# A change to a kernel

A Trainium2 kernel in raw Bass. Each change is traced through the code before it is run; then its result is given, and at the end why.

## The inputs

From the reference program:

~~~python
D_MODEL = 1024
BATCH = 1
SEQ = 512
DEPTH = 1
N_HEADS = 8
HEAD_DIM = 64
V_DIM = 2 * HEAD_DIM
ROPE_THETA = 10000.0
Q_BLOCK = 128
SSM_GROUP = 16
SSM_GROUPS = 32
SSM_WIDTH = SSM_GROUP * SSM_GROUPS
SSM_STATE = 64
DT_MIN = 0.001
DT_MAX = 0.1
D_FF = 2816
CONV_WIDTH = 3
EPS = 1e-6
QK_COLS = N_HEADS * 2 * HEAD_DIM
V_COLS = N_HEADS * V_DIM
GATE_COLS = 2 * D_MODEL
IN_COLS = 2 * QK_COLS + V_COLS + SSM_WIDTH + GATE_COLS
N_ATTN_HEADS = 8
ATTN_WIDTH = N_ATTN_HEADS * HEAD_DIM
DILATED_PATTERNS = ((128, 1), (512, 4), (2048, 16))
SPAN = 128
MAX_DILATION = 16
PAD_MULT = MAX_DILATION * SPAN
LRU_WIDTH = D_MODEL // 2
N_LRU_BLOCKS = 8
LRU_BLOCK = LRU_WIDTH // N_LRU_BLOCKS
CONV_WIDTH_2 = 4
LRU_C = 8.0
MIX_WIDTH = ATTN_WIDTH + LRU_WIDTH
IN_WIDTH = 3 * ATTN_WIDTH + 2 * LRU_WIDTH
D_FF_2 = 4 * D_MODEL
NORM_EPS = 1e-6
_drawn_inputs = setup_inputs
def setup_inputs(seed=0):
    out = dict(first_inputs(seed))
    for name, value in second_inputs(seed + 1).items():
        if name != "x":
            out[name + "_2"] = value
    return out
def setup_inputs(seed=0):
    import zlib
    import numpy as np
    out = dict(_drawn_inputs(seed))
    spreads = {}
    factors = {'q_norm_gain': 4.401,
     'k_norm_gain': 5.575,
     'lambda_q1': 64.0,
     'subln_gain': 3.762,
     'ssm_a_re': 64.0,
     'ssm_a_im': 32.296,
     'ssm_log_dt': 34.336,
     'ssm_b_re': 45.744,
     'ssm_b_im': 46.008,
     'ssm_c_re': 45.88,
     'ssm_c_im': 45.752,
     'b_glu': 49.986,
     'norm2_gain': 3.644,
     'conv_b': 3.052,
     'b_rgate_2': 64.0,
     'b_igate_2': 64.0,
     'mix_norm_pre_2': 7.285,
     'mix_norm_post_2': 8.0,
     'mlp_norm_pre_2': 8.0,
     'mlp_norm_post_2': 8.0,
     'conv_b_2': 8.0}
    for name, (base, spread) in spreads.items():
        noise = np.random.default_rng([zlib.crc32(name.encode()), seed]).standard_normal(out[name].shape)
        drawn = base * np.exp(spread * noise) if base else spread * noise
        out[name] = __import__('jax').numpy.asarray(drawn.astype(out[name].dtype))
    for name, factor in factors.items():
        out[name] = (out[name] * factor).astype(out[name].dtype)
    return out
~~~

## The kernel

This version passes the check below. Parts that the changes do not touch are left out, as marked.

~~~python
from contextlib import ExitStack
import concourse.bass as bass
from concourse import mybir
P = 128
T = 512
D = 1024
KT = D // P
HEADS = 8
QB = T // P
FF1 = 2816 // P
FF2 = 4096 // P
SSM_T = 512 // P
# ... lines 13 to 16 left out
STEP = 8
NCH = T // STEP
GRP = 16
EPS = 1e-6
LAM_INIT = 0.8 - 0.6
TWO_PI = 6.283185307179586
# ... lines 23 to 28 stand in the diff
def adds_until(n):
    return FIRST_ADDS + sum(KT - 1 if i in SPLIT_SUMS else KT - 2 for i in range(2, n))
SMALL = 221312
F32 = mybir.dt.float32
# ... lines 33 to 79 left out
UNITS = unit_order()
UNIT = {name: n for n, name in enumerate(UNITS)}
TILE = {}
TILES_AFTER = []
# ... lines 84 to 90 left out
        TILE[_n] = _o
        _o += 1
    TILES_AFTER.append(_o)
SPLIT = {}
# ... lines 95 to 97 left out
    SPLIT[_n] = _o
# ... lines 99 to 147 left out
def build(nc, weights, x_dram, consts, rope, masks, params, ssm_b, ssm_c, lru_w, out):
    with ExitStack() as ctx:
        def sb(name, shape, dt=F32, scope=ctx):
            return scope.enter_context(nc.sbuf_tensor(name, shape, dt))
        def sem(name):
            return ctx.enter_context(nc.semaphore(name))
        w_raw = sb("w_raw", [P, RING, KT, P])
        w_hi = sb("w_hi", [P, RING, KT, P], F32R)
        w_lo = sb("w_lo", [P, RING, KT, P], F32R)
        x_hi = sb("x_hi", [P, KT, T], F32R)
        x_lo = sb("x_lo", [P, KT, T], F32R)
# ... lines 159 to 162 left out
        nrm, sqr = pairs[:, 0:2], pairs[:, 2:4]
        rstd = sb("rstd", [P, T])
# ... lines 165 to 172 left out
        cst, msk, prm, lam_t, lcf, soft, blocks, gain_swapped = small()
# ... lines 174 to 215 left out
        acc = sb("acc", [P, KT, T])
        with ExitStack() as s:
            mx2_hi = sb("mx2_hi", [P, KT, T], F32R, scope=s)
            mx2_lo = sb("mx2_lo", [P, KT, T], F32R, scope=s)
# ... lines 220 to 228 left out
        ra, ii = acc[:, 0:4], acc[:, 4:8]
        pr2 = prob2[:, 0:4].rearrange("p (n c) t -> p n c t", c=2)
        pt2 = [a.rearrange("p c (b q) -> p c b q", q=P) for a in (prob2[:, 4:6], acc[:, 4:6])]
        with ExitStack() as s:
            act2_hi = sb("act2_hi", [P, 2, CHUNK, T], F32R, scope=s)
# ... lines 234 to 239 stand in the diff
        u_rows = pairs[:].rearrange("p a t -> p (a t)").rearrange("p (g c) -> p g c", c=NCH)
        mag_t = gates[:, 6:8, :].rearrange("p a t -> p (a t)").rearrange("p (n c) -> p n c", c=NCH)
        b_lane = hid[:, 4:6, :]
# ... lines 243 to 264 left out
        def o_half(h, low):
            slot = o_slots[2 * h + low]
# ... lines 267 to 273 left out
        pg = [psum(f"pg{b}", [P, T]) for b in range(2)]
        px, py = psum("px", [P, T]), psum("py", [P, T])
        ps = [psum(f"ps{b}", [P, 2, T]) for b in range(2)]
        w_landed = [sem(f"w_landed{s}") for s in range(RING)]
        hi_done = sem("hi_done")
        lo_in = [sem(f"lo_in{s}") for s in range(RING)]
        tile_done = sem("tile_done")
        pg_free = [sem(f"pg_free{b}") for b in range(2)]
        px_full, px_free = sem("px_full"), sem("px_free")
        py_full, py_free = sem("py_full"), sem("py_free")
        ps_full, ps_free = sem("ps_full"), [sem(f"ps_free{b}") for b in range(2)]
        src_done, xhi_done, xlo_done = sem("src_done"), sem("xhi_done"), sem("xlo_done")
        x_landed = [sem(f"x_landed{n}") for n in range(4)]
        m_landed = sem("m_landed")
        c_landed, p_landed, s_landed, r_landed, l_landed, x2_landed = (
            sem(n) for n in ("c_landed", "p_landed", "s_landed", "r_landed", "l_landed", "x2_landed"))
        stored = sem("stored")
        sum_high, sum_low = sem("sum_high"), sem("sum_low")
        sq_done, sq_read, rstd_ready = sem("sq_done"), sem("sq_read"), sem("rstd_ready")
        mid_full, mid_read, mid_sq, mid_add, mid_scaled = (
            sem(n) for n in ("mid_full", "mid_read", "mid_sq", "mid_add", "mid_scaled"))
        lane_act, lane_dve, lam_dve = sem("lane_act"), sem("lane_dve"), sem("lam_dve")
        e_made, g_made, scanned, states, toep_zero, kt_made = (
            sem(n) for n in ("e_made", "g_made", "scanned", "states", "toep_zero", "kt_made"))
        u_out, u_in, k_out, k_in = (sem(n) for n in ("u_out", "u_in", "k_out", "k_in"))
        swapped = [sem("swapped_k"), sem("swapped_q")]
        ones_made, lo_first, hi_second = sem("ones_made"), sem("lo_first"), sem("hi_second")
        sums_low, blocks_made = [sem("k_low"), sem("q_low"), sem("o_low")], sem("blocks_made")
        gelu_done, gate_done = sem("gelu_done"), sem("gate_done")
        act_c, dve_c = sem("act_c"), sem("dve_c")
        roped, maxed, combed, o_sq, o_done = (sem(n) for n in ("roped", "maxed", "combed", "o_sq", "o_done"))
        rs_k, rs_q, rs_o = sem("rs_k"), sem("rs_q"), sem("rs_o")
        cnv_act, silu_done, res_done = sem("cnv_act"), sem("silu_done"), sem("res_done")
        fin_mul, fin_pe, fin_act, fin_pool, fin_done = (sem(n) for n in ("fin_mul", "fin_pe", "fin_act", "fin_pool", "fin_done"))
        half_sum, half_ln = sem("half_sum"), sem("half_ln")
        xc_act, xc_done, la_done, tt_dve, tt_act, lru_h = (sem(n) for n in ("xc_act", "xc_done", "la_done", "tt_dve", "tt_act", "lru_h"))
        pv2_hi, cnv_done, gelu2_done, acc_done = sem("pv2_hi"), sem("cnv_done"), sem("gelu2_done"), sem("acc_done")
# ... lines 311 to 313 left out
        mult = cst[:, C_MULT:C_MULT + T]
# ... lines 315 to 323 left out
        def lows(u):
            return 16 * (u // RING + (u % RING > 0))
        def evacuated(eng, name):
            eng.wait_ge(pg_free[TILE[name] % 2], TILE[name] // 2 + 1)
        def px_read(eng, name):
            eng.wait_ge(px_free, XUSE[name] + 1)
# ... lines 330 to 332 left out
            eng.wait_ge(ps_free[SUSE[name] % 2], SUSE[name] // 2 + 1)
        def ps_ready(eng, name):
            eng.wait_ge(ps_full, SUSE[name] + 1)
# ... lines 336 to 342 stand in the diff
        fin_banks = [four, [last_bank[0], last_bank[1], four[0], four[1]]]
        block = ctx.enter_context(nc.Block())
        @block.sync
        def _(sp):
            for n in range(4):
                sp.dma_start(hid[:, 2 * n:2 * n + 2], x_dram[:, 2 * n:2 * n + 2]).then_inc(x_landed[n], 16)
            def weights_to(u):
                sp.dma_start(w_raw[:, u], weights[u].rearrange("p (k m) -> p k m", k=KT)).then_inc(w_landed[u], 16)
# ... lines 351 to 359 left out
            def next_weights(u):
                if u == RING:
                    sp.wait_ge(lo_first, 1)
                else:
                    sp.wait_ge(lo_in[u % RING], lows(u - RING))
                sp.dma_start(w_raw[:, u % RING], weights[u].rearrange("p (k m) -> p k m", k=KT))\
                    .then_inc(w_landed[u % RING], 16)
# ... lines 367 to 386 left out
            def weights_range(first, end):
# ... lines 388 to 390 left out
                with sp.Fori(inner, outer) as r:
                    for s in range(RING):
                        sp.wait_ge(lo_in[s], r * 16 if s > 0 else r * 16 - 16)
                        sp.dma_start(w_raw[:, s], weights[r * RING + s].rearrange("p (k m) -> p k m", k=KT))\
                            .then_inc(w_landed[s], 16)
# ... lines 396 to 412 left out
            for half, cols in enumerate(halves):
                for k in FIN_ORDER:
                    if k < ON_PE:
                        sp.wait_ge(fin_act, ON_PE * half + k + 1)
                    elif k < ON_PE + ON_POOL:
# ... lines 418 to 420 left out
                    sp.dma_start(out[:, k, cols], hid[:, k, cols]).then_inc(stored, 16)
            sp.wait_ge(stored, 16 * 2 * KT)
        @block.gpsimd
# ... lines 424 to 448 stand in the diff
                    pool.wait_ge(fin_mul, KT * half + FIN_ORDER.index(k) + 1)
                    pool.tensor_tensor(hid[:, k, cols], hid[:, k, cols], acc[:, k, cols], ALU.add).then_inc(fin_pool, 1)
        @block.tensor
        def _(pe):
            def tile(u, o, xh, xl, first_split=None, ks=range(KT), off=0, ahead_of=None):
                s, bank = u % RING, pg[o % 2]
                if u == 0:
                    pe.wait_ge(lo_first, 1)
                else:
                    pe.wait_ge(lo_in[s], lows(u))
                if o >= 2:
                    pe.wait_ge(pg_free[o % 2], o // 2)
                ks = list(ks)
                for n, k in enumerate(ks):
                    if ahead_of is not None:
                        ahead_of(k)
                    if first_split is not None:
                        pe.wait_ge(xlo_done, first_split + n + 1)
                    wh, wl = w_hi[:, s, off + k, :], w_lo[:, s, off + k, :]
# ... lines 468 to 470 left out
                last.then_inc(tile_done, 1)
            def named(name, xh, xl, **kw):
                tile(UNIT[name], TILE[name], xh, xl, **kw)
            def first_pair():
# ... lines 475 to 477 left out
                for k in range(KT):
                    pe.wait_ge(xlo_done, SPLIT["norm1"] + k + 1)
# ... lines 480 to 482 left out
                    if k == KT - 1:
                        last.then_inc(tile_done, 1)
# ... lines 485 to 488 left out
                    if k == 5:
                        pe.wait_ge(lo_in[1], lows(1))
# ... lines 491 to 496 left out
                last.then_inc(tile_done, 1)
# ... lines 498 to 511 left out
            def statistic(n, between=None):
                x_use(("stat", n))
                if n in SPLIT_SUMS:
                    pe.wait_ge(sum_low, SPLIT_SUMS.index(n) + 1)
                    pe.matmul(px[:], blocks[:, 0], pairs_r[:, 2], start=True, stop=False)
                    pe.matmul(px[:], blocks[:, 0], pairs_r[:, 3], start=False, stop=True).then_inc(px_full, 1)
# ... lines 518 to 522 left out
                pe.wait_ge(sq_done, KT * n)
                pe.matmul(px[:], ones, sqr[:, (KT - 1) % 2], start=False, stop=True).then_inc(px_full, 1)
            pe.wait_ge(ones_made, 1)
            for k in range(FIRST_ON_PE):
                pe.wait_ge(sq_done, k + 1)
# ... lines 528 to 530 left out
            pe.wait_ge(sq_done, KT)
            pe.matmul(px[:], ones_first, sq_first[:, KT - 1], start=False, stop=True).then_inc(px_full, 1)
# ... lines 533 to 535 left out
            pe.matmul(px[:, 0:2], ones, lam_t[:, 0:2], start=True, stop=True).then_inc(px_full, 1)
# ... lines 537 to 654 left out
            for h in range(1, HEADS + 2):
                g = h - 1
                attends = g < HEADS
# ... lines 658 to 712 left out
            def mid_sum(half, part):
                cols = halves[half]
                if part == 0:
                    if half == 0:
                        x_use(("stat", 4))
                        pe.wait_ge(mid_add, 1)
                    else:
                        x_use(("stat4", 1))
                        pe.wait_ge(sq_read, adds_until(4) + KT - 2)
                    pe.matmul(px[:, cols], ones, sq_sum[4][:, cols], start=True, stop=False)
                else:
                    if half == 0:
                        pe.wait_ge(mid_sq, 2)
# ... lines 726 to 733 stand in the diff
            def last_outputs():
                for half, cols in enumerate(halves):
                    for m in (6, 7):
                        s = UNIT[("out2", m)] % RING
                        if half == 0:
                            pe.wait_ge(lo_in[s], lows(UNIT[("out2", m)]))
                            pe.wait_ge(pg_free[TILE[("out2", m)] % 2], TILE[("out2", m)] // 2)
# ... lines 741 to 771 stand in the diff
                    if half == 0:
                        x_use(("half", 0))
                    else:
                        evacuated(pe, ("down2", 3, KT - 2))
                    pe.wait_ge(sq_read, adds_until(6) + KT - 2)
                    pe.matmul(sum_bank[half][:, cols], ones, sq_sum[6][:, cols], start=True, stop=False)
                else:
                    pe.wait_ge(sq_done, KT * 5 + KT + half)
                    pe.matmul(sum_bank[half][:, cols], ones, sqr[:, (KT - 1) % 2, cols], start=False, stop=True)                        .then_inc(half_sum, 1)
            def last_unit(name):
                s = UNIT[name] % RING
                pe.wait_ge(lo_in[s], lows(UNIT[name]))
                pe.wait_ge(pg_free[TILE[name] % 2], TILE[name] // 2)
                for half, cols in enumerate(halves):
                    bank = last_bank[half]
                    for k in range(KT):
                        if half == 1 and k in (2, 4):
                            last_sum(0, k // 2 - 1)
                        wh, wl = w_hi[:, s, k, :], w_lo[:, s, k, :]
                        xh, xl = act2_hi[:, 1, k, cols], act2_lo[:, 1, k, cols]
                        pe.matmul(bank[:, cols], wh, xh, start=k == 0, stop=False)
                        pe.matmul(bank[:, cols], wh, xl, start=False, stop=False)
                        last = pe.matmul(bank[:, cols], wl, xh, start=False, stop=k == KT - 1)
                    last.then_inc(tile_done, 1)
            def ffn(tiles, ups, down, split_in, split_act, hi, lo_, stat_n):
                order = ffn_order(tiles)
# ... lines 798 to 804 stand in the diff
                                named((up, i), XH, XL, first_split=SPLIT[split_in] if first else None,
                                      ahead_of=inside(2) if first and stat_n == 3 else None)
                            if stat_n == 6 and i == KT + 3:
                                statistic(5)
                    else:
                        for m in range(KT):
                            if stat_n == 6 and (kind, c, m) == order[-1] + (KT - 1,):
                                last_unit((down, c, m))
                                continue
                            named((down, c, m), lambda k: hi[:, c % 2, k], lambda k: lo_[:, c % 2, k], ks=range(b - a),
                                  first_split=SPLIT[split_act] + a if m == 0 else None)
            ffn(FF1, ("fgate", "fval"), "down", "norm2", "act", act_hi, act_lo, 3)
            def lru_gate(t):
                for c, (bank, use, full, name) in enumerate(((px, x_use, px_full, "rg"), (py, y_use, py_full, "ig"))):
# ... lines 819 to 899 left out
            def last_pair(k):
                if k >= 4:
                    pe.wait_ge(xlo_done, SPLIT["rec"] + k - 3)
# ... lines 903 to 914 left out
            def product(k, half):
                pe.wait_ge(fin_mul, KT * half + FIN_ORDER.index(k) + 1)
                pe.matmul(fin_banks[half][k][:, halves[half]], ident, acc[:, k, halves[half]], start=False, stop=True).then_inc(fin_pe, 1)
# ... lines 918 to 932 left out
        def _(act):
            sent = {}
            def put(ins, s):
                ins.then_inc(s, 1)
                sent[s.name] = sent.get(s.name, 0) + 1
                return sent[s.name]
            def hi(u):
                if u >= len(UNITS):
# ... lines 941 to 950 stand in the diff
                act.wait_ge(tile_done, TILE[name] + 1)
                return pg[TILE[name] % 2][:]
            def free(ins, name):
                ins.then_inc(pg_free[TILE[name] % 2], 1)
# ... lines 955 to 961 left out
            def square(n, k, src):
                if k >= 2:
                    act.wait_ge(sq_read, adds_until(n) + max(1, k - 2))
                elif n > 1:
                    act.wait_ge(px_full, XUSE[("stat4", 1) if n == 5 else ("stat", n - 1)] + 1)
# ... lines 967 to 972 left out
            def inverse_root(n, dst, power=-0.5):
# ... lines 974 to 976 left out
                act.activation(dst[:], px[:], ACT.Ln, bias=soft[:, 0, 0:1] if n == 1 else cc(C_EPS), scale=1.0 / D).then_inc(px_free, 1)
# ... lines 978 to 985 left out
            act.wait_ge(w_landed[0], 16)
# ... lines 987 to 989 left out
            act.wait_ge(w_landed[1], 16)
# ... lines 991 to 994 left out
            for k in range(KT):
# ... lines 996 to 999 left out
                if k in (1, 3):
                    u = k // 2 + 2
                    act.wait_ge(w_landed[u], 16)
                    act.activation(w_hi[:, u], w_raw[:, u], ACT.Copy)
                if k == 4:
                    act.wait_ge(c_landed, 16)
                    px_ready("lam")
                    act.activation(lam_t[:, 2:4], px[:, 0:2], ACT.Exp).then_inc(px_free, 1)
# ... lines 1008 to 1022 left out
            act.activation(blocks[:, 1], block_ones, ACT.Copy).then_inc(blocks_made, 1)
            def gate(g):
                ahead(("gate", g))
                free(act.activation(gates[:, g], done(("gate", g)), ACT.Sigmoid), ("gate", g))
            for n, g in enumerate(GATES_FIRST):
# ... lines 1028 to 1034 left out
                if n == 4:
                    px_ready("kt")
                    act.activation(rstd[:], px[:], ACT.Copy).then_inc(px_free, 1)
                if n == 10:
                    for half in range(2):
                        use = ("y", half)
                        bank = ps_ready(act, use)
                        for h in range(2):
                            ins = act.activation(y_tok[half].rearrange("p s (w h c) -> p h w s c", h=2, c=GRP)[:, h],
                                                 bank[:, h, :].rearrange("p (w s c) -> p w s c", s=STEP, c=GRP), ACT.Copy)
                        ins.then_inc(ps_free[SUSE[use] % 2], 1)
                if n == 11:
                    for half in range(2):
                        use = ("yt", half)
                        bank = ps_ready(act, use)
                        for t in range(2):
                            ins = act.activation(y5[:, 2 * half + t].rearrange("p (c s) -> p s c", s=STEP),
                                                 bank[:].rearrange("p a t -> p (a t)").rearrange("p (s a c) -> p a s c", s=STEP, c=NCH)[:, t],
                                                 ACT.Gelu_apprx_tanh)
                        ins.then_inc(ps_free[SUSE[use] % 2], 1)
# ... lines 1055 to 1059 left out
            def exps(use, dst, w, i, negmax, sums):
                act.wait_ge(maxed, EXPS[use] + 1)
                bank = ps_ready(act, use)
                for c in range(2):
                    kw = {"accum_out": sums[:, i % 2, 2 + c:3 + c]} if sums is not None else {}
                    ins = act.activation(dst[:, c, 0:w], bank[:, c, 0:w], ACT.Exp, bias=negmax[:, i % 2, c:c + 1], **kw)
                    ins.then_inc(ps_free[SUSE[use] % 2] if c else act_c, 1)
# ... lines 1067 to 1070 left out
            def turned(h, i):
                w = P * (i + 1)
                bank = ps_ready(act, ("t", h, i))
                act.activation(pt[:, 0:i + 1, P * i:w], bank[:, 0, 0:w].rearrange("p (j q) -> p j q", q=P), ACT.Copy)\
                    .then_inc(ps_free[SUSE[("t", h, i)] % 2], 1)
            def kq_out(h, name, n, gain):
                a = done((name, h))
                if h > 0:
                    act.wait_ge(roped, 2 * h - 1 + n)
                act.activation(sq_hi[n], a, ACT.Square)
                free(act.activation(kq_raw[:, n], a, ACT.Copy), (name, h))
            def head_root(use, n, eps, scale, ready):
                if use[0] == "ssq_o":
                    py_ready(use)
                    act.activation(kq_rs[:, n], py[:], ACT.Ln, bias=cc(eps), scale=scale).then_inc(py_free, 1)
                    py_read(act, use)
                else:
                    px_ready(use)
                    act.activation(kq_rs[:, n], px[:], ACT.Ln, bias=cc(eps), scale=scale).then_inc(px_free, 1)
                    px_read(act, use)
                put(act.activation(kq_rs[:, n], kq_rs[:, n], ACT.Exp, scale=-0.5), ready)
            def glu(m):
                if m % 2 == 0:
                    ahead(("glu", m // 2))
# ... lines 1095 to 1101 stand in the diff
            ahead(("v", 0))
            free(act.activation(v_raw[:], done(("v", 0)), ACT.Copy), ("v", 0))
            for m in range(SSM_T):
                glu(m)
            ln_and_exp()
            ahead(("q", 0))
            for m in range(SSM_T):
                split_hi("s", m, s_hi[:, m], y5[:, m])
            kq_out(0, "q", 1, "qg")
            for n in range(4):
                ahead(("ssm", n))
# ... lines 1113 to 1115 left out
            def o_high(h):
                if h == 0:
                    act.wait_ge(roped, 2 * HEADS)
                act.wait_ge(o_done, h + 1)
                put(act.activation(o_half(h, 0), hid[:, h], ACT.Copy), xhi_done)
# ... lines 1121 to 1136 stand in the diff
                    act.wait_ge(maxed, EXPS[("s", HEADS - 1, QB - 1)] + 1)
                    for o in (5, 6):
                        o_high(o)
                if h >= 2:
# ... lines 1141 to 1154 stand in the diff
                    head_root(("ssq_k", h), 0, C_EPS, 1.0 / 64, rs_k)
                if h >= 2:
                    if h >= 3:
                        act.wait_ge(o_done, h - 2)
                    head_root(("ssq_o", h - 2), 2, C_EPS, 1.0 / P, rs_o)
                if attends:
                    exps1(g, 2)
                    exps1(g, 3)
                if h < HEADS:
                    ahead(("v", h))
                    free(act.activation(v_raw[:], done(("v", h)), ACT.Copy), ("v", h))
                    head_root(("ssq_q", h), 1, C_EPS64, 1.0, rs_q)
# ... lines 1167 to 1172 stand in the diff
                evacuated(act, ("gate", g))
                act.activation(gates[:, g], gates[:, g], ACT.Sigmoid).then_inc(gate_done, 1)
            for m in range(KT):
                ahead(("attn", m))
                if m >= 2:
                    if m == 2:
                        act.wait_ge(xlo_done, SPLIT["o"] + KT)
# ... lines 1180 to 1193 left out
            for kind, c in order:
                a, b = chunks_of(FF1)[c]
                if kind == "up":
                    if c >= 2:
                        act.wait_ge(tile_done, TILE[("down", c - 2, KT - 1)] + 1)
                    for i in range(a, b):
# ... lines 1200 to 1203 left out
                        put(act.activation(cnv[:, i % 2, 0], cu[:, 0], ACT.Identity, bias=par("cb", i),
                                           scale=par("cw", 88 + i)), cnv_act)
# ... lines 1206 to 1209 left out
                        put(act.activation(cnv[:, i % 2, 1], cu[:, 1], ACT.Identity, bias=par("cb", FF1 + i),
                                           scale=par("cw", 88 + FF1 + i)), cnv_act)
# ... lines 1212 to 1227 left out
            def lru_gate(t):
                px_ready(("rg", t))
                act.activation(ra[:, t], px[:], ACT.Sigmoid, bias=par("b_r", t)).then_inc(px_free, 1)
                py_ready(("ig", t))
                act.activation(ii[:, t], py[:], ACT.Sigmoid, bias=par("b_i", t)).then_inc(py_free, 1)
            for t in range(LRU_T):
                ahead(("xr", t))
                evacuated(act, ("xr", t))
                put(act.activation(xc[:, t], sqr[:, t % 2], ACT.Identity, bias=par("cb2", t),
                                   scale=par("cw2", 12 + t)), xc_act)
# ... lines 1238 to 1249 left out
            def values2(j):
                px_ready(("vt2", j))
                act.activation(vv2[:], px[:].rearrange("p (b d) -> p b d", d=P), ACT.Copy).then_inc(px_free, 1)
            for j in range(PAIRS + 1):
# ... lines 1254 to 1284 left out
                for t in GR_AT[j]:
                    split_hi("rec", t, mx2_hi[:, 4 + t], nrm[:, t % 2])
                if g >= 0:
                    py_ready(("pv2", g))
                    put(act.activation(mx2_hi[:, g], py[:], ACT.Copy), pv2_hi)
# ... lines 1290 to 1292 left out
            act.wait_ge(tile_done, TILE[("gr", 3)] + 1)
            for m in range(6):
                ahead(("out2", m))
# ... lines 1296 to 1315 stand in the diff
                act.activation(rstd[:, cols], px[:, cols], ACT.Ln, bias=cc(C_EPS), scale=1.0 / D).then_inc(px_free, 1)
                px_read(act, use)
                put(act.activation(rstd[:, cols], rstd[:, cols], ACT.Exp, scale=-0.5), rstd_ready)
# ... lines 1319 to 1346 stand in the diff
                if kind == "up":
# ... lines 1348 to 1359 stand in the diff
                            free(act.activation(rel[:], a_ff, ACT.Relu), ("ff", i))
                        split_hi("act2", i, act2_hi[:, c % 2, i - a], nrm[:, i % 2])
                        if 0 <= i - 2 < KT:
                            square(5, i - 2, hid[:, i - 2])
                        if i == KT + 2:
# ... lines 1365 to 1377 left out
            for half, cols in enumerate(halves):
# ... lines 1379 to 1382 left out
                act.activation(rstd[:, cols], sum_bank[half][:, cols], ACT.Ln, bias=cc(C_EPS), scale=1.0 / D).then_inc(half_ln, 1)
                act.wait_ge(half_ln, half + 1)
                put(act.activation(sum_bank[half][:, cols], rstd[:, cols], ACT.Exp, scale=-0.5), rstd_ready)
            for half, cols in enumerate(halves):
                for k in range(ON_PE):
                    act.wait_ge(fin_pe, ON_PE * half + k + 1)
                    act.activation(hid[:, k, cols], fin_banks[half][k][:, cols], ACT.Copy).then_inc(fin_act, 1)
        @block.vector
        def _(dve):
            sent = {}
            def put(ins, s):
                ins.then_inc(s, 1)
                sent[s.name] = sent.get(s.name, 0) + 1
                dve.wait_ge(s, sent[s.name])
            def link(ins):
                put(ins, dve_c)
            def done(name):
                dve.wait_ge(tile_done, TILE[name] + 1)
                return pg[TILE[name] % 2][:]
            def free(ins, name):
                ins.then_inc(pg_free[TILE[name] % 2], 1)
                evacuated(dve, name)
            def tt_(out_, a, b, op=ALU.mult):
                return dve.tensor_tensor(out_, a, b, op)
# ... lines 1407 to 1413 left out
            def root_ready(n):
                dve.wait_ge(rstd_ready, n)
            def add_squares(n, k):
                if 1 <= k < (KT if n in SPLIT_SUMS else KT - 1):
                    dve.wait_ge(sq_done, KT * (n - 1) + k + 1)
# ... lines 1419 to 1429 left out
            dve.memset(soft[:, 0, 0:1], EPS).then_inc(ones_made, 1)
            for k in range(FIRST_ON_PE + 1, KT - 1):
                dve.wait_ge(sq_done, k + 1)
# ... lines 1433 to 1565 left out
            spare = [(L_C2, L_S2), (L_C4, L_S4)]
# ... lines 1567 to 1645 left out
            def maximum(use, w, i, s):
                bank = ps_ready(dve, use)
                put(dve.tensor_reduce(s[:, i % 2, 0:2], bank[:, :, 0:w], AX.X, ALU.max, negate=True), maxed)
# ... lines 1649 to 1658 left out
            def turned(h, i):
                w = P * (i + 1)
                bank = ps_ready(dve, ("t", h, i))
                dve.tensor_copy(pt[:, 0:i + 1, P * i:w], bank[:, 0, 0:w].rearrange("p (j q) -> p j q", q=P))\
                    .then_inc(ps_free[SUSE[("t", h, i)] % 2], 1)
                ps_read(dve, ("t", h, i))
# ... lines 1665 to 1689 left out
            link(ts(rtab[64:96, 1], rtab[64:96, 1], -1.0, ALU.mult))
# ... lines 1691 to 1695 left out
            ssm_out(3)
            rope_step(0, "q", 1, rs_q, qq)
            for h in range(1, HEADS + 2):
                g = h - 1
# ... lines 1700 to 1710 stand in the diff
                    o_rest(h - 2)
                if attends:
                    turned(g, 1)
                if h < HEADS:
# ... lines 1715 to 1837 left out
            for j in range(1, PAIRS + 1):
# ... lines 1839 to 1872 left out
                if g >= 0:
                    dve.wait_ge(pv2_hi, g + 1)
                    tt_(mx2_lo[:, g], py[:], mx2_hi[:, g].bitcast(F32), ALU.subtract).then_inc(py_free, 1)
                    py_read(dve, ("pv2", g))
            def gained_lo(n, dst, src, gain, hi_):
                dve.wait_ge(xhi_done, n + 1)
                put(stt(dst, src, gain, hi_.bitcast(F32), ALU.mult, ALU.subtract), xlo_done)
            for m in range(6):
                add_squares(4, m)
            def mid_added(half):
                cols = halves[half]
                if half == 0:
                    dve.wait_ge(mid_sq, 1)
                else:
                    dve.wait_ge(sq_done, KT * 3 + 7)
# ... lines 1888 to 1894 stand in the diff
                gained_lo(SPLIT["norm4"] + KT * half + k, x_lo[:, k, cols], hid[:, k, cols], par("mlp_pre", k), x_hi[:, k, cols])
# ... lines 1896 to 1902 stand in the diff
                    if (half, k) == (0, 1):
                        mid_added(1)
                norm4_lo(half, KT - 1)
            order = ffn_order(FF2)
            for kind, c in order:
                a, b = chunks_of(FF2)[c]
# ... lines 1909 to 1914 stand in the diff
                            if i == a:
                                root_ready(6)
                            link(tt_(nrm[:, i % 2], rel[:], rel[:]))
                            put(tt_(nrm[:, i % 2], nrm[:, i % 2], rstd_sq[:]), src_done)
                        split_lo(SPLIT["act2"] + i, act2_lo[:, c % 2, i - a], nrm[:, i % 2], act2_hi[:, c % 2, i - a])
# ... lines 1920 to 1933 left out
            def last_tile(half):
                name, cols = ("down2", 3, KT - 1), halves[half]
                dve.wait_ge(tile_done, TILE[name] + 1 + half)
# ... lines 1937 to 1945 left out
def _units(i):
    import numpy as np
    def tiles(w, m):
# ... lines 1949 to 2049 left out
~~~

## The check

Each version is built for the chip and then run in the instruction-level simulator with its race detector on. The run must end, and the outputs must be finite and agree with the reference within bounds. A version can fail by a data race, a semaphore race, a deadlock, NaN or inf, wrong values, a read of memory that it has not written, or a refusal by the build. The simulator fills memory that was never written with NaN and refuses most reads of bytes that still belong to an earlier tile.

## Change 1, to the kernel above

~~~diff
--- before.py
+++ after.py
@@ -23,6 +23,7 @@
 RING = 4
 BIG = 12582912.0
 ON_PE, ON_POOL, HALF = 4, 3, T // 2
+LATE = 3
 FIN_ORDER = (0, 4, 1, 5, 2, 6, 3, 7)
 FIRST_ON_PE, FIRST_ADDS = 3, 3
 SPLIT_SUMS = (2, 3, 5)
@@ -234,6 +235,16 @@
             act2_lo = sb("act2_lo", [P, 2, CHUNK, T], F32R, scope=s)
             rel = sb("rel", [P, T], scope=s)
             rstd_sq = sb("rstd_sq", [P, T], scope=s)
+        spare = act2_lo[:].rearrange("p c k t -> p (c k t)").rearrange("p (n k m) -> p n k m", k=KT, m=P)
+        def high_of(u):
+            n = u - UNIT[("ff", 0)]
+            return spare[:, n] if 0 <= n < RING else w_hi[:, u % RING]
+        def low_of(u):
+            n = u - UNIT[("ff", 0)]
+            return spare[:, RING + n] if 0 <= n < RING else w_lo[:, u % RING]
+        def tiles_before(u):
+            n = u - UNIT[("ff", 0)]
+            return TILES_AFTER[u - 2 * RING] if RING <= n < 2 * RING else TILES_AFTER[u - RING]
         sq_sum = {n: rstd_sq if n == 5 else rstd for n in range(1, 7)}
         b_in = gates[:, 4:6, :].rearrange("p a t -> p (a t)").rearrange("p (s r m) -> p s r m", r=2, m=P)
         c_in = gates[:, 6:8, :]
@@ -336,7 +347,8 @@
             return ps[SUSE[name] % 2]
         halves = [slice(0, HALF), slice(HALF, T)]
         mid_bank = {m: (pg[TILE[("out2", m)] % 2], bank) for m, bank in ((6, py), (7, ps[1][:, 1]))}
-        ff_bank = [(pg[TILE[("ff", 0)] % 2], ps[0][:, 0]), (pg[TILE[("ff", 1)] % 2], ps[0][:, 1]), (py, ps[1][:, 0])]
+        ff_bank = [(pg[TILE[("ff", 0)] % 2], ps[1][:, 0]), (pg[TILE[("ff", 1)] % 2], py),
+                   (ps[0][:, 0], ps[1][:, 1]), (ps[0][:, 1], pg[TILE[("ff", 0)] % 2])]
         last_bank = [pg[TILE[("down2", 3, KT - 1)] % 2], py]
         sum_bank = [px, pg[TILE[("down2", 3, KT - 2)] % 2]]
         four = [ps[0][:, 0], ps[0][:, 1], ps[1][:, 0], ps[1][:, 1]]
@@ -424,25 +436,13 @@
         def _(pool):
             def lo(u, s):
                 pool.wait_ge(hi_done, u + 1)
-                pool.dma_start(w_lo[:, s], w_raw[:, s], accum_op=ALU.add).then_inc(lo_in[s], 16)
+                pool.dma_start(low_of(u), w_raw[:, s], accum_op=ALU.add).then_inc(lo_in[s], 16)
             for v in range(1, 11):
                 lo(v, v % RING)
             ps_read(pool, (("er", 1), 0))
             ps_read(pool, (("er", 1), 1))
             pool.memset(toep[:], 0.0).then_inc(toep_zero, 1)
-            def scaled_by_root(half, tiles):
-                cols = halves[half]
-                pool.wait_ge(rstd_ready, 4 + half)
-                for k in tiles:
-                    pool.tensor_tensor(acc[:, k, cols], acc[:, k, cols], rstd[:, cols], ALU.mult).then_inc(mid_scaled, 1)
             for v in range(11, len(UNITS)):
-                if v == UNIT[("ff", 2)]:
-                    scaled_by_root(0, range(0, 3))
-                if v == UNIT[("ff", 3)]:
-                    scaled_by_root(0, range(3, KT))
-                    scaled_by_root(1, range(0, 4))
-                if v == UNIT[("ff", 4)]:
-                    scaled_by_root(1, range(4, KT))
                 lo(v, v % RING)
             for half, cols in enumerate(halves):
                 for k in range(ON_PE, ON_PE + ON_POOL):
@@ -726,8 +726,8 @@
                     else:
                         pe.wait_ge(sq_done, KT * 4)
                     pe.matmul(px[:, cols], ones, sqr[:, (KT - 1) % 2, cols], start=False, stop=True).then_inc(px_full, 1)
-            def half_products(bank, s, k, xh, xl, cols):
-                wh, wl = w_hi[:, s, k, :], w_lo[:, s, k, :]
+            def half_products(bank, u, k, xh, xl, cols):
+                wh, wl = high_of(u)[:, k], low_of(u)[:, k]
                 pe.matmul(bank[:, cols], wh, xh[:, k, cols], start=k == 0, stop=False)
                 pe.matmul(bank[:, cols], wh, xl[:, k, cols], start=False, stop=False)
                 return pe.matmul(bank[:, cols], wl, xh[:, k, cols], start=False, stop=k == KT - 1)
@@ -741,31 +741,35 @@
                         for k in range(KT):
                             if (half, m) == (1, 6) and k in (1, 3):
                                 mid_sum(0, k // 2)
-                            last = half_products(mid_bank[m][half], s, k, mx2_hi, mx2_lo, cols)
+                            last = half_products(mid_bank[m][half], UNIT[("out2", m)], k, mx2_hi, mx2_lo, cols)
                         last.then_inc(tile_done if half else mid_full, 1)
             def first_units():
-                slot = [UNIT[("ff", i)] % RING for i in range(3)]
-                for half, cols in enumerate(halves):
-                    for i in range(2):
-                        if half == 0:
-                            pe.wait_ge(lo_in[slot[i]], lows(UNIT[("ff", i)]))
+                def products(i, k, half):
+                    u = UNIT[("ff", i)]
+                    if k == 0 and half == 0:
+                        pe.wait_ge(lo_in[u % RING], lows(u))
+                        if i < 2:
                             pe.wait_ge(pg_free[TILE[("ff", i)] % 2], TILE[("ff", i)] // 2)
-                    if half == 1:
-                        pe.wait_ge(mid_read, 2)
-                    for k in range(KT):
-                        if half == 0 and k in (1, 3):
-                            mid_sum(1, k // 2)
-                        pe.wait_ge(xlo_done, SPLIT["norm4"] + KT * half + k + 1)
-                        for i in range(2):
-                            last = half_products(ff_bank[i][half], slot[i], k, x_hi, x_lo, cols)
-                            if half == 1 and k == KT - 1:
-                                last.then_inc(tile_done, 1)
-                    if half == 0:
-                        pe.wait_ge(lo_in[slot[2]], lows(UNIT[("ff", 2)]))
-                        pe.wait_ge(mid_read, 1)
-                    for k in range(KT):
-                        last = half_products(ff_bank[2][half], slot[2], k, x_hi, x_lo, cols)
-                last.then_inc(tile_done, 1)
+                    if k == 0 and half == 1 and i > 0:
+                        pe.wait_ge(mid_read, i)
+                    last = half_products(ff_bank[i][half], u, k, x_hi, x_lo, halves[half])
+                    if k == KT - 1 and half == 0 and i == 0:
+                        last.then_inc(mid_full, 1)
+                    if k == KT - 1 and half == 1:
+                        last.then_inc(tile_done, 1)
+                for step in range(KT + LATE):
+                    if step in (1, 3):
+                        mid_sum(1, step // 2)
+                    if step < KT:
+                        pe.wait_ge(xlo_done, SPLIT["norm4"] + step + 1)
+                        for i in range(3):
+                            products(i, step, 0)
+                    if step >= LATE:
+                        products(3, step - LATE, 0)
+                for k in range(KT):
+                    pe.wait_ge(xlo_done, SPLIT["norm4"] + KT + k + 1)
+                    for i in range(4):
+                        products(i, k, 1)
             def last_sum(half, part):
                 cols = halves[half]
                 if part == 0:
@@ -798,7 +802,7 @@
                 for kind, c in order:
                     a, b = chunks_of(tiles)[c]
                     if kind == "up":
-                        begin = 3 if stat_n == 6 and a == 0 else a
+                        begin = 4 if stat_n == 6 and a == 0 else a
                         for i in range(begin, b):
                             for n, up in enumerate(ups):
                                 first = a == 0 and i == begin and n == 0
@@ -941,10 +945,20 @@
                     return
                 s = u % RING
                 act.wait_ge(w_landed[s], 16 * (u // RING + 1))
-                if u >= RING:
-                    act.wait_ge(tile_done, TILES_AFTER[u - RING])
-                act.activation(w_hi[:, s], w_raw[:, s], ACT.Copy)
-                put(act.activation(w_lo[:, s], w_raw[:, s], ACT.Copy, scale=-1.0), hi_done)
+                if u >= RING and not 0 <= u - UNIT[("ff", 0)] < RING:
+                    act.wait_ge(tile_done, tiles_before(u))
+                act.activation(high_of(u), w_raw[:, s], ACT.Copy)
+                put(act.activation(low_of(u), w_raw[:, s], ACT.Copy, scale=-1.0), hi_done)
+            def hi_parts(name):
+                u = UNIT[name]
+                s = u % RING
+                act.wait_ge(w_landed[s], 16 * (u // RING + 1))
+                if not 0 <= u - UNIT[("ff", 0)] < RING:
+                    act.wait_ge(tile_done, tiles_before(u))
+                act.activation(high_of(u), w_raw[:, s], ACT.Copy)
+                yield
+                put(act.activation(low_of(u), w_raw[:, s], ACT.Copy, scale=-1.0), hi_done)
+                yield
             def ahead(name):
                 hi(UNIT[name] + RING - 1)
             def done(name):
@@ -1095,7 +1109,6 @@
                 a = done(("glu", m))
                 free(act.activation(hid[:, m], a, ACT.Sigmoid, bias=par("b_glu", m)), ("glu", m))
             def late_gate(g):
-                ahead(("gate", g))
                 free(act.activation(gates[:, g], done(("gate", g)), ACT.Copy), ("gate", g))
             ahead(("k", 0))
             kq_out(0, "k", 0, "kg")
@@ -1121,16 +1134,17 @@
             for h in range(1, HEADS + 2):
                 g = h - 1
                 attends = g < HEADS
-                if h < HEADS:
-                    ahead(("k", h))
-                    kq_out(h, "k", 0, "kg")
-                else:
-                    late_gate(4 if h == HEADS else 7)
+                ahead(("k", h) if h < HEADS else ("gate", 4 if h == HEADS else 7))
                 if h >= 2:
                     turned(h - 2, 2)
                 if attends:
                     px_ready(("vt", g))
                     act.activation(vv[:, g % 2], px[:].rearrange("p (j d) -> p j d", d=P), ACT.Copy).then_inc(px_free, 1)
+                if h < HEADS:
+                    kq_out(h, "k", 0, "kg")
+                else:
+                    late_gate(4 if h == HEADS else 7)
+                if attends:
                     exps1(g, 0)
                     exps1(g, 1)
                 if h == HEADS + 1:
@@ -1141,14 +1155,14 @@
                     py_ready(("pv", h - 2))
                     put(act.activation(sq_hi[2] if h <= HEADS else nrm[:, 0], py[:], ACT.Square), o_sq)
                     act.activation(hid[:, h - 2], py[:], ACT.Copy).then_inc(py_free, 1)
+                if h <= HEADS:
+                    ahead(("q", h) if h < HEADS else ("gate", 5))
+                if attends:
+                    turned(g, 0)
                 if h < HEADS:
-                    ahead(("q", h))
                     kq_out(h, "q", 1, "qg")
                 if h == HEADS:
                     late_gate(5)
-                if attends:
-                    turned(g, 0)
-                if h == HEADS:
                     for o in range(2):
                         o_high(o)
                 if h < HEADS:
@@ -1167,6 +1181,7 @@
                 if h == HEADS:
                     for o in range(2, 5):
                         o_high(o)
+                    ahead(("gate", 6))
                     late_gate(6)
             o_high(HEADS - 1)
             for g in GATES_LAST:
@@ -1296,20 +1311,25 @@
                 a = done(("out2", m))
                 square(4, m, a)
                 free(act.activation(acc[:, m], a, ACT.Copy), ("out2", m))
-            def mid_out(m, half):
+            def mid_square(m, half):
                 cols = halves[half]
                 if half == 0:
                     act.wait_ge(mid_full, m - 5)
                     act.wait_ge(sq_read, adds_until(4) + m - 2)
+                    act.activation(sqr[:, m % 2, cols], mid_bank[m][0][:, cols], ACT.Square).then_inc(mid_sq, 1)
                 else:
                     act.wait_ge(tile_done, TILE[("out2", m)] + 1)
-                bank = mid_bank[m][half]
+                    put(act.activation(sqr[:, m % 2, cols], mid_bank[m][1][:, cols], ACT.Square), sq_done)
+            def mid_copy(m, half):
+                cols = halves[half]
+                ins = act.activation(acc[:, m, cols], mid_bank[m][half][:, cols], ACT.Copy)
                 if half == 0:
-                    act.activation(sqr[:, m % 2, cols], bank[:, cols], ACT.Square).then_inc(mid_sq, 1)
-                    free(act.activation(acc[:, m, cols], bank[:, cols], ACT.Copy), ("out2", m))
+                    free(ins, ("out2", m))
                 else:
-                    put(act.activation(sqr[:, m % 2, cols], bank[:, cols], ACT.Square), sq_done)
-                    act.activation(acc[:, m, cols], bank[:, cols], ACT.Copy).then_inc(mid_read, 1)
+                    ins.then_inc(mid_read, 1)
+            def mid_out(m, half):
+                mid_square(m, half)
+                mid_copy(m, half)
             def mid_root(half, use):
                 cols = halves[half]
                 px_ready(use)
@@ -1319,28 +1339,37 @@
             def norm4_hi(half, k):
                 act.wait_ge(res_done, KT * half + k + 1)
                 put(act.activation(x_hi[:, k, halves[half]], hid[:, k, halves[half]], ACT.Copy, scale=par("mlp_pre", k)), xhi_done)
-            ahead(("out2", 6))
+            hi(UNIT[("ff", 1)])
             mid_out(6, 0)
-            mid_out(7, 0)
+            hi(UNIT[("ff", 2)])
+            mid_square(7, 0)
             mid_root(0, ("stat", 4))
-            mid_out(6, 1)
+            mid_copy(7, 0)
+            mid_square(6, 1)
+            w3 = hi_parts(("ff", 3))
             norm4_hi(0, 0)
-            u = UNIT[("out2", 7)] + RING - 1
-            act.wait_ge(w_landed[u % RING], 16 * (u // RING + 1))
-            act.wait_ge(tile_done, TILES_AFTER[u - RING])
-            act.activation(w_hi[:, u % RING], w_raw[:, u % RING], ACT.Copy)
+            next(w3)
             norm4_hi(0, 1)
-            put(act.activation(w_lo[:, u % RING], w_raw[:, u % RING], ACT.Copy, scale=-1.0), hi_done)
+            next(w3)
             norm4_hi(0, 2)
-            mid_out(7, 1)
+            mid_square(7, 1)
+            mid_copy(6, 1)
             norm4_hi(0, 3)
+            mid_copy(7, 1)
             norm4_hi(0, 4)
             mid_root(1, ("stat4", 1))
             for k in range(5, KT):
                 norm4_hi(0, k)
-            ahead(("ff", 0))
+            w4, w5 = hi_parts(("ff", 4)), hi_parts(("ff", 5))
             for k in range(KT):
                 norm4_hi(1, k)
+                if k == 0:
+                    act.wait_ge(mid_full, 3)
+                    act.activation(rel[:, halves[0]], ff_bank[0][0][:, halves[0]], ACT.Relu).then_inc(mid_read, 1)
+                if k in (1, 2):
+                    next(w4)
+                if k in (4, 5):
+                    next(w5)
             order = ffn_order(FF2)
             for kind, c in order:
                 a, b = chunks_of(FF2)[c]
@@ -1348,12 +1377,14 @@
                     if c >= 2:
                         act.wait_ge(tile_done, TILE[("down2", c - 2, KT - 1)] + 1)
                     for i in range(a, b):
-                        if i > 0:
+                        if i > 2:
                             ahead(("ff", i))
                         a_ff = done(("ff", i))
                         act.wait_ge(src_done, SRC["act2"] + i)
-                        if i < 3:
+                        if i < 4:
                             for half, cols in enumerate(halves):
+                                if (i, half) == (0, 0):
+                                    continue
                                 last = act.activation(rel[:, cols], ff_bank[i][half][:, cols], ACT.Relu)
                             free(last, ("ff", i))
                         else:
@@ -1700,11 +1731,12 @@
                 attends = g < HEADS
                 if h >= 2:
                     turned(h - 2, 3)
+                if attends:
+                    maximum(("s", g, 0), P, 0, soft)
+                    maximum(("s", g, 1), 2 * P, 1, soft)
                 if h < HEADS:
                     kq_rest(h, "k", 0)
                 if attends:
-                    maximum(("s", g, 0), P, 0, soft)
-                    maximum(("s", g, 1), 2 * P, 1, soft)
                     combine(g, 0)
                     combine(g, 1)
                 if 2 <= h <= HEADS:
@@ -1888,7 +1920,7 @@
                 put(tt_(rstd_sum[:, cols], rstd_sum[:, cols], sqr[:, 0, cols], ALU.add), sq_read if half else mid_add)
             def norm4_res(half, k):
                 cols = halves[half]
-                dve.wait_ge(mid_scaled, KT * half + k + 1)
+                put(tt_(acc[:, k, cols], acc[:, k, cols], rstd[:, cols]), mid_scaled)
                 put(stt(hid[:, k, cols], acc[:, k, cols], par("mix_post", k), hid[:, k, cols], ALU.mult, ALU.add), res_done)
             def norm4_lo(half, k):
                 cols = halves[half]
@@ -1896,7 +1928,12 @@
             rstd_sum = sq_sum[4]
             mid_added(0)
             for half in range(2):
+                root_ready(4 + half)
                 for k in range(KT):
+                    if half == 0 and k >= 6:
+                        evacuated(dve, ("out2", k))
+                    if half == 1 and k >= 6:
+                        dve.wait_ge(mid_read, k - 5)
                     norm4_res(half, k)
                     if k > 0:
                         norm4_lo(half, k - 1)
@@ -1909,6 +1946,8 @@
                 if kind == "up":
                     for i in range(a, b):
                         evacuated(dve, ("ff", i))
+                        if i == 0:
+                            dve.wait_ge(tile_done, TILE[("ff", 3)] + 1)
                         if c < 3:
                             put(tt_(nrm[:, i % 2], rel[:], rel[:]), src_done)
                         else:
~~~

### Trace

1. The hunks in order:
- `LATE = 3`.
- `spare` views `act2_lo` as eight weight slots; `high_of`, `low_of` and `tiles_before` are new.
- `ff_bank` now holds four bank pairs.
- Pool: `lo` targets `low_of(u)`, and `scaled_by_root` is removed.
- PE: `half_products` takes `u`, `first_units` is rewritten for ff0..3, and `begin` becomes 4.
- ACT weights: `hi` gets new tile waits, and `hi_parts` is added.
- ACT layer 1 heads: `ahead`, `kq_out`, `turned` and `late_gate` are reordered.
- ACT mid norm: `mid_out` is split, weight preparation is interleaved, and ff0's first-half relu comes early with a third `mid_read`.
- ACT relu branch: `i < 4`.
- DVE: `maximum` precedes `kq_rest`; `norm4_res` scales by `rstd` itself; there are new waits before acc reads and one on ff3's tile.

2. Does `spare` fit? Four up chunks of eight tiles (the last down is `("down2", 3, 7)`) give 2\*8\*512 = 8192 elements, and eight slots of 8\*128 take 8192. The highs of ff0..3 fill `act2_lo[:, 0]` and the lows fill `act2_lo[:, 1]`. The first real write there is `split_lo` for i = 0 on DVE, after `dve.wait_ge(tile_done, TILE[("ff", 3)] + 1)`. PE has read all four units by then, and its `lo_in` waits covered the accumulating DMAs. Closed by that wait.

3. May ff0's high be written without a tile wait? It comes from `ahead(("out2", 5))`, after `done(("out2", 4))`. The earlier tenants of those bytes are in left-out lines. `act2_hi` (32 KiB) covers exactly `mx2_hi` plus `mx2_lo`, if it starts where they did, so out2's operands lie outside `act2_lo`. The printed lines show no conflict.

4. Slots for ff4 to ff7: `tiles_before(ff4)` is `TILES_AFTER[u - 8]`, the unit out2 4, the last tenant of that `w_hi` slot, since ff0..3 bypassed it. For ff8, `u - RING` is ff4. The order of `hi_done` is ff0 (`ahead(out2,5)`), ff1, ff2, ff3 (`w3`), ff4 and ff5 (`w4`, `w5`, two `next` each), then ff6 at i = 3 from `if i > 2: ahead`. No unit is skipped or doubled, so Pool's `hi_done, u + 1` is met in order.

5. Removing Pool's scaling removed its waits on `rstd_ready`. DVE now has `root_ready(4 + half)`. For acc 6 and 7 it has `evacuated(dve, ("out2", k))` in half 0 and `mid_read` >= 1, 2 in half 1. ACT increments `mid_read` at copy(6,1), copy(7,1) and the early relu, giving 1, 2, 3. The product is followed by `put(..., mid_scaled)`, which waits before `stt` reads acc. That read-after-write is covered.

6. Can the mid norm deadlock? PE step 0 needs bank frees from copy(6,0) and copy(7,0). The latter follows `mid_root(0)`, whose sum PE issues earlier, in `last_outputs`. PE step 1 needs `mid_added(1)`, which waits for `sq_done` 24+6+1 = 31, given by `mid_square(6, 1)`. PE step 3 needs `sq_done` 32 from `mid_square(7, 1)`, which follows `norm4_hi(0, 2)` and needs of PE only work up to the end of `last_outputs`. `mid_root(1)` needs PE step 3, which needs x_lo for k <= 2. The ACT wait `mid_full, 3` needs PE step 7, whose x_hi parts come earlier on ACT. No cycle here.

7. Banks during `first_units`. Four `tile_done` increments in order make the TILE numbers of ff0..3 consecutive. Let A = `pg[TILE[ff0] % 2]` and B the other. Half 0 uses A, B, ps0[0], ps0[1]. Half 1 uses ps1[0], py, ps1[1], A. Entry to py waits `mid_read` 1 and ps1[1] waits 2. A for ff3 waits 3, which is the relu that read ff0's first half from A. Entry into A is ordered.

8. Who protects ff3's second half in A until ACT reads it? The next PE unit is ff4, as `begin = 4`. It runs through `tile`: `bank = pg[o % 2]` with o = TILE[ff0] + 4, which is A again. Its guard is `pe.wait_ge(pg_free[o % 2], o // 2)`. Tiles of A's parity are ff0 and ff2, so the guard is met once ff2 is freed. But ff3 has B's parity: `free(last, ("ff", 3))` increments `pg_free` of B. That free guards ff5, not ff4.

9. Does another wait hold ff4 back? `lo_in` for ff4 belongs to `w4`, prepared among the `norm4_hi(1, k)` calls. `first_split=SPLIT["norm4"]` asks for at most 8 splits, while PE has already waited for 16. `ahead_of` is only for `stat_n == 3`, and `statistic(5)` comes at i = 11. None of these makes ff4 wait for ACT's relu of ff3.

10. The ACT side: i = 2 runs `free(last, ("ff", 2))`, then `split_hi` and `square`. At i = 3 it runs `ahead(("ff", 3))`, two Copy activations over 1024 elements for ff6, then waits `src_done` for i = 3, and only then reads `ff_bank[3][1]`, A's second half. PE is released at ff2's free, so its first matmul of ff4 (start, all 512 columns) can write A before or during that relu. The Trainium skill's PSUM page says the hardware does not arbitrate when TensorE writes a bank that ScalarE reads: it must be guarded by bank and quadrant. `first_mm` also overwrites the data, so the relu could take ff4's values for ff3.

11. Did the earlier layout have this hole? There ff2 was in py and ps1[0], outside the pg pair, and ff0 and ff1 held their own pg only in half 0. ff3 went through `tile` in its own parity bank. The new pair `(ps0[1], pg of ff0)` is the first to place a tile in the other parity's bank, and no wait was added.

12. Remaining places. The early relu writes the first half of `rel`; DVE reads it after ff0's `pg_free`, which a later ACT instruction signals on a strict FIFO queue. In the layer 1 heads, ACT now takes the `vt` copy before `kq_out`, and DVE takes `maximum` before `kq_rest`. PE's matching order is left out, so a cycle there can be neither shown nor excluded. The gates' `ahead` calls keep unit order 4, 5, 6, 7.

13. Weighing: the spare slots, the scaling and the mid-norm handshakes are ordered. The fault is ff4's write into bank A against ACT's read of ff3's second half: the PE wait counts ff2's free, and nothing orders it after ff3's relu. The two Copies in between make the overlap practically certain. Wrong values would follow, but the detector should meet the unordered PSUM access first. The forecast is a data race.

Verdict before the run: it fails with a data race (chance of passing: 4 in 100).

### Result

The version failed with a data race.

~~~text
PsumBankConflict: PSUM bank conflict (core 0): Activation READ(pg0) and the earlier PE WRITE(pg0) both use PSUM bank 0, partitions 0-31, and nothing orders them: the earlier instruction is PE instruction #4918 and engine Activation is only synchronized with PE instructions through #4909.
Prior Instruction I-6571 :  PE Matmult out=[dt.float32@pg0_set:[[512, 128], [1, 512]]] in=[dt.float32r@x_hi_set+1024:[[4096, 128], [1, 512]], dt.float32r@w_lo_set+2304:[[4096, 128], [1, 128]]] start_tensor_calc=False stop_tensor_calc=False tile_size=(128, 128) tile_position=(0, 0) 
Current Instruction I-10064 : ACT Activation out=[dt.float32@rel_set+256:[[512, 128], [1, 256]]] in=[dt.float32@pg0_set+256:[[512, 128], [1, 256]], 0, 1, 0] func=ActivationFunctionType.Relu  update:S[pg_free1]++1
~~~

## Trying a fix

Step 8 found it: the message's Relu reads `pg0` columns 256 on and increments `pg_free1`, hence ff3; the 512-column Matmult on `w_lo` is ff4. PE needs ff3's own free before ff4. Waiting there keeps the new bank layout.

~~~diff
--- before.py
+++ after.py
@@ -804,4 +804,6 @@
                     if kind == "up":
                         begin = 4 if stat_n == 6 and a == 0 else a
+                        if begin > a:
+                            evacuated(pe, ("ff", begin - 1))
                         for i in range(begin, b):
                             for n, up in enumerate(ups):
~~~

The wait counts `TILE[("ff", 3)] // 2 + 1` on `pg_free1`, which only ff3's free completes; it also stands after ff2's relu. ACT reaches that free without ff4: `ahead(("ff", 3))` needs only out2's tile and ff6's landed weights, and `src_done` needs ff2's relu. So no cycle is visible, and ff5's free comes later. What remains is a later fault that this early stop hid, perhaps in the left-out feed-forward lines. Chance of passing: 88 in 100.

The patched version passed the check.

The run confirms that the added wait orders ff4's write after ff3's relu and that no deadlock or wrong value follows; the patched version was not run on a chip. It cures the fault and keeps the new bank layout. The price is an overlap: PE cannot start ff4 during ff6's two Copies or the `src_done` wait that precede ff3's relus. ff5 already waited for the same free, and no other printed place needs the wait.

## Why change 1 failed

The deciding rule comes from the Trainium skill's PSUM page: a TensorE write and a ScalarE read of one bank and quadrant must be ordered. Before the change, ff3 went through `tile` into its own parity's bank, so the `pg_free` count that guarded the next tile there included its relu. A chip could be harmed (not run): an overlap raises a collision, and if PE comes first without one, `start` replaces ff3's products.

The trace in hindsight. Steps 8 to 10 decided it, and they hold. Step 3 (earlier tenants of the spare bytes) and step 12 (PE's order in the layer 1 heads) rested on left-out lines. The patched version keeps both unchanged, so the simulator accepts them; that settles nothing about the chip. "Practically certain" overlap in step 13 was an estimate: the message shows missing order and an earlier PE write.

To carry over. When a tile's result is moved to a PSUM bank outside its usual rotation, find the next writer of that physical bank and check that some wait orders it after the read of the moved data, on whichever semaphore, and not merely after an earlier tile's free.
